# A change to a kernel

A Trainium2 kernel in Tile for eight cores. Each change is traced through the code before it is run; then its result is given, and at the end why.

## The inputs

From the reference program:

~~~python
D_MODEL = 1024
BATCH = 1
SEQ = 256
DEPTH = 2
GRID_W = 64
CTX_LEN = 256
N_EVEN = (DEPTH + 1) // 2
N_ODD = DEPTH // 2
MLA_HEADS = 8
MLA_NOPE = 64
MLA_ROPE = 32
MLA_V = 64
Q_LORA = 256
KV_LORA = 128
Q_BLOCK = 128
POOL_WINDOWS = (2, 4, 8, 16)
POOL_GROUP = 128
POOL_WIDTH = POOL_GROUP * len(POOL_WINDOWS)
RET_HEADS = 8
RET_DK = 128
RET_DV = 256
RET_CHUNK = 128
RET_QK_W = RET_HEADS * RET_DK
RET_V_W = RET_HEADS * RET_DV
D_FF = 4 * D_MODEL
ROPE_BASE = 10000.0
EPS = 1e-6
EVEN_IN = Q_LORA + KV_LORA + MLA_ROPE + POOL_WIDTH
EVEN_MIX = MLA_HEADS * MLA_V + POOL_WIDTH
ODD_IN = 2 * RET_QK_W + 2 * RET_V_W
ODD_MIX = RET_V_W
kernel_name = 'hybrid_mla_pool_retention_dit'
_drawn_inputs = setup_float32
def setup_float32(seed: int = 0) -> dict:
    key = jax.random.key(0)
    keys = jax.random.split(key, 22)
    def nrm(i, shape, scale=1.0):
        return jax.random.normal(keys[i], shape, jnp.float32) * scale
    def gain(i, shape):
        return 1.0 + nrm(i, shape, 0.02)
    D = D_MODEL
    return {
        'x': nrm(0, (BATCH, SEQ, D)),
        'c': nrm(1, (BATCH, D)),
        'ctx': nrm(2, (BATCH, CTX_LEN, D)),
        'c_ctx': nrm(3, (D,)),
        'w_ada': nrm(4, (DEPTH, D, 6 * D), 0.5 * D ** -0.5),
        'b_ada': nrm(5, (DEPTH, 6 * D), 0.02),
        'g_mix_pre': gain(6, (DEPTH, D)),
        'g_mix_post': gain(7, (DEPTH, D)),
        'g_ffn_pre': gain(8, (DEPTH, D)),
        'g_ffn_post': gain(9, (DEPTH, D)),
        'w_ffn_in': nrm(10, (DEPTH, D, D_FF), D ** -0.5),
        'w_ffn_out': nrm(11, (DEPTH, D_FF, D), D_FF ** -0.5),
        'w_in_even': nrm(12, (N_EVEN, D, EVEN_IN), D ** -0.5),
        'g_q_lora': gain(13, (N_EVEN, Q_LORA)),
        'g_kv_lora': gain(14, (N_EVEN, KV_LORA)),
        'w_uq': nrm(15, (N_EVEN, Q_LORA, MLA_HEADS * (MLA_NOPE + MLA_ROPE)), Q_LORA ** -0.5),
        'w_ukv': nrm(16, (N_EVEN, KV_LORA, MLA_HEADS * (MLA_NOPE + MLA_V)), KV_LORA ** -0.5),
        'w_pool': nrm(17, (N_EVEN, len(POOL_WINDOWS), POOL_GROUP, POOL_GROUP), POOL_GROUP ** -0.5),
        'pool_scale': gain(18, (N_EVEN, POOL_WIDTH)),
        'w_out_even': nrm(19, (N_EVEN, EVEN_MIX, D), EVEN_MIX ** -0.5),
        'w_in_odd': nrm(20, (N_ODD, D, ODD_IN), D ** -0.5),
        'w_out_odd': nrm(21, (N_ODD, ODD_MIX, D), ODD_MIX ** -0.5),
    }
def setup_float32(seed=0):
    import zlib
    import numpy as np
    out = dict(_drawn_inputs(seed))
    spreads = {}
    factors = {'g_mix_pre': 4.609,
     'g_mix_post': 6.765,
     'g_ffn_pre': 6.223,
     'g_ffn_post': 6.592,
     'g_q_lora': 8.0,
     'g_kv_lora': 8.0,
     'pool_scale': 8.0}
    for name, (base, spread) in spreads.items():
        noise = np.random.default_rng([zlib.crc32(name.encode()), seed]).standard_normal(out[name].shape)
        drawn = base * np.exp(spread * noise) if base else spread * noise
        out[name] = jnp.asarray(drawn.astype(out[name].dtype))
    for name, factor in factors.items():
        out[name] = (out[name] * factor).astype(out[name].dtype)
    return out
def setup_inputs():
    return {k: jnp.asarray(v).astype(jnp.bfloat16) for k, v in setup_float32(0).items()}
~~~

## The kernel

This version passes the check below.

~~~python
from contextlib import ExitStack
import ml_dtypes
import numpy as np
import concourse.bass as bass
from concourse import mybir
FP = mybir.dt.float32
BF = mybir.dt.bfloat16
ACT = mybir.ActivationFunctionType
ALU = mybir.AluOpType
AX = mybir.AxisListType
MESH = ("core_a", "core_b", "hbm")
GROUPS = [list(range(8))]
NP_BF = ml_dtypes.bfloat16
T = 32
EPS = 1e-6
def input_shard_spec():
    return {
        "x": (None, MESH, None),
        "ctx": (None, MESH, None),
        "c": (None, MESH),
        "c_ctx": (MESH,),
        "w_ada": (None, MESH, None),
        "w_ffn_in": (None, None, MESH),
        "w_ffn_out": (None, MESH, None),
        "w_out_odd": (None, MESH, None),
        "pool_scale": (None, MESH),
    }
def _angles(dim, n):
    half = dim // 2
    quarter = half // 2
    freqs = np.float32(10000.0) ** (-np.arange(0, half, 2, dtype=np.float32) / np.float32(half))
    tok = np.arange(n)
    pos = [(tok // 64).astype(np.float32), (tok % 64).astype(np.float32)]
    ang = np.concatenate([np.tile(p[:, None] * freqs[None, :], (1, 2)) for p in pos], axis=1)
    sign = np.tile(np.concatenate([-np.ones(quarter), np.ones(quarter)]), 2)
    return ang.astype(np.float64), sign
def _partner(dim):
    quarter = dim // 4
    return np.arange(dim) ^ quarter
def _tables():
    t = {}
    scale = (64 + 32) ** -0.5
    ang, sign = _angles(32, 256)
    cos, sin = np.cos(ang).T, (np.sin(ang) * sign).T
    tq = np.zeros((128, 512))
    tq[:64] = scale
    tq[64:96, :256] = cos * scale
    tq[96:, :256] = sin * scale
    tq[64:96, 256:] = scale
    swap = _partner(32)
    tkr = np.zeros((8, 128, 128))
    for r in range(8):
        own = slice(r * T, (r + 1) * T)
        tkr[r, :32, :T] = cos[:, own]
        tkr[r, :32, T:64] = 1.0
        tkr[r, :32, 64:64 + T] = sin[swap][:, own]
    dup = np.zeros((128, 128))
    for j in range(32):
        for dst in (64, 96):
            dup[j, dst + j] = 1.0
            dup[32 + j, dst + swap[j]] = 1.0
    t["ident"] = np.eye(128)
    band = np.zeros((8, 128, 2, 256))
    for r in range(8):
        w = (2, 4, 8, 16)[r // 2]
        m = np.zeros((256, 256))
        for o in range(256):
            lo, hi = max(o - w // 2, 0), min(o + w - w // 2, 256)
            m[lo:hi, o] += 1.0 / (hi - lo)
            m[o, o] -= 1.0
        band[r] = m.reshape(2, 128, 256).transpose(1, 0, 2)
    every = lambda a: np.broadcast_to(a, (8,) + a.shape)
    t["even"] = np.concatenate([tkr, every(dup), every(tq), band.reshape(8, 128, 512)], axis=2)
    ang, sign = _angles(128, 256)
    swap = _partner(128)
    rope = np.concatenate([np.cos(ang).T, (np.sin(ang) * sign).T[swap]], axis=1)
    perm = np.zeros((128, 128))
    perm[np.arange(128), swap] = 1.0
    logs = np.log1p(-np.exp2(-5.0 - np.arange(8, dtype=np.float64)))
    dec = np.zeros((8, 128, 4, 256))
    n = np.arange(256)
    for h in range(8):
        gf, gb = logs[h], logs[7 - h]
        l = np.arange(256)
        ctx = np.exp((n[None, :] + 1 + 255 - l[:, None]) * gf) + np.exp((256 - n[None, :] + l[:, None]) * gb)
        d = n[None, :] - l[:, None]
        lat = np.where(d >= 0, np.exp(np.maximum(d, 0) * gf), np.exp(np.maximum(-d, 0) * gb))
        full = np.concatenate([ctx, lat], axis=0) * 128 ** -0.5
        dec[h] = full.reshape(4, 128, 256).transpose(1, 0, 2)
    t["odd"] = np.concatenate([every(rope), every(perm), dec.reshape(8, 128, 1024)], axis=2)
    return {k: np.ascontiguousarray(v).astype(NP_BF) for k, v in t.items()}
def kernel(tc, ins, outs):
    nc = tc.nc
    V, S, P, SP, G = nc.vector, nc.scalar, nc.tensor, nc.sync, nc.gpsimd
    tab = {k: nc.inline_tensor(v, name=f"tab_{k}") for k, v in _tables().items()}
    pid = SP.partition_id()
    ET = mybir.EngineType
    SYNC = mybir.DependencyInfo(mybir.DependencyClass.Sync, mybir.DependencyReason.DATA)
    with ExitStack() as es:
        sb = es.enter_context(tc.sbuf_pool(name="sb", bufs=1))
        wk = es.enter_context(tc.sbuf_pool(name="wk", bufs=2))
        ps = es.enter_context(tc.psum_pool(name="ps", bufs=1))
        def tile(shape, dt, name):
            return sb.tile(shape, dt, name=name)
        def big(shape, dt=FP):
            return ps.tile(shape, dt, name="big", tag="big", bufs=6)
        def stat(shape, dt=FP):
            return ps.tile(shape, dt, name="stat", tag="stat", bufs=1)
        gate_on = [None]
        def load(t, src, eng=SP):
            i = eng.dma_start(out=t, in_=src)
            if gate_on[0] is not None:
                tc.add_manual_dep(i.ins, gate_on[0].ins.name, SYNC, reason="load window")
            return i
        HPART = ((0, 2), (2, 8))
        YPART = ((0, 4), (4, 6), (6, 8))
        bufs = {}
        def dest(name, shape, dt=BF):
            bufs[name] = tile(shape, dt, "r_" + name)
        dest("modA", [128, 8, 32], FP)
        dest("modB", [128, 8, 48], FP)
        dest("modC", [128, 8, 48], FP)
        dest("modD", [128, 8, 64], FP)
        dest("lora0", [128, 8, 128])
        dest("lora1", [128, 8, 128])
        dest("pool", [128, 8, 64])
        dest("y0lat", [128, 8, T])
        dest("y0ctx", [128, 8, T])
        for n in ("h0lat", "h0ctx", "h1lat", "h1ctx", "h2lat"):
            for i, (k0, k1) in enumerate(HPART):
                dest(n + str(i), [128, 8, (k1 - k0) * T])
        for n in ("f0lat", "f0ctx", "y1lat", "f1lat"):
            for i, (k0, k1) in enumerate(YPART):
                dest(n + str(i), [128, 8, (k1 - k0) * T])
        dest("fin", [128, 8, 256])
        names = list(bufs)
        cc = es.enter_context(
            tc.collective(replica_groups=GROUPS, shared_outs=[bufs[n][:] for n in names], sems=len(names))
        )
        sems = dict(zip(names, cc.sems))
        es.enter_context(tc.manual_schedule(engines={ET.PE, ET.Activation, ET.DVE, ET.SP, ET.Pool}))
        def gather(name, src):
            inc = cc.remote_dma_broadcast_einops(bufs[name][:], src, remote_sem=sems[name], repeat="R p f -> S p R f")
            cc.wait_inc(sems[name], inc, acquire=[bufs[name][:]])
        def alltoall(name, src):
            inc = cc.remote_dma_broadcast_einops(bufs[name][:], src, remote_sem=sems[name], rearrange="R p S f -> S p R f")
            cc.wait_inc(sems[name], inc, acquire=[bufs[name][:]])
        cpair = tile([128, 2], BF, "cpair")
        vec2 = tile([67, 128], BF, "vec2")
        vec1 = tile([96, 128], BF, "vec1")
        xin = tile([64, 1024], BF, "xin")
        ident = tile([128, 128], BF, "ident")
        load(cpair[:, 0:1], ins["c"][0].unsqueeze(1), S)
        load(cpair[:, 1:2], ins["c_ctx"][:].unsqueeze(1), S)
        S.preload_act_table_set("natural_log_exp_and_others")
        wada = [sb.tile([128, 6144], BF, name="wada0", tag="wada0"), None]
        load(wada[0][:, 0:2048], ins["w_ada"][0, :, 0:2048])
        load(xin[0:T, :], ins["x"][0])
        load(ident[:], tab["ident"][:, :])
        load(xin[T:64, :], ins["ctx"][0])
        win = sb.tile([128, 8, 928], BF, name="win", tag="win")
        wsrc = ins["w_in_even"][0].rearrange("(k p) n -> p k n", p=128)
        load(win[:, 0:4, 0:512], wsrc[:, 0:4, 0:512])
        load(win[:, 4:6, 0:512], wsrc[:, 4:6, 0:512])
        for i, g in enumerate(("g_mix_pre", "g_mix_post", "g_ffn_pre", "g_ffn_post")):
            load(vec2[16 * i:16 * i + 16, :], ins[g][:, :].rearrange("l (k p) -> (l k) p", p=128), G)
        load(vec2[64:66, :], ins["g_q_lora"][0].rearrange("(k p) -> k p", p=128), G)
        load(vec2[66:67, :], ins["g_kv_lora"][0:1, :], G)
        load(vec1[:], ins["b_ada"][:, :].rearrange("l (c p) -> (l c) p", p=128), S)
        eps = tile([128, 1], FP, "eps")
        V.memset(eps[:], EPS)
        ones = {}
        for n in (1024, 256, 128):
            ones[n] = tile([128, 128], BF, f"ones{n}")
            V.memset(ones[n][:], 1.0 / n)
        blank = tile([128, 512], BF, "blank")
        V.memset(blank[:], 0.0)
        lsrc = tile([128, 2, T, 2, 2], BF, "lsrc")
        V.memset(lsrc[:], 0.0)
        vv = tile([128, 4, 128], BF, "vv")
        V.memset(vv[:, :, 64:128], 0.0)
        pw = tile([128, 2, 2, 128], BF, "pw")
        V.memset(pw[:, :, :, 0:64], 0.0)
        wk2 = tile([128, 128], BF, "wk2")
        V.memset(wk2[:, 64:128], 0.0)
        psc_b = tile([128, 1], BF, "psc_b")
        V.memset(psc_b[0:64, :], 1.0)
        pwarm = ps.tile([128, 512], FP, name="pwarm", tag="pwarm", bufs=1)
        def warm(n, w=512):
            for _ in range(n):
                P.matmul(pwarm[:, 0:w], lhsT=blank[:, 0:128], rhs=blank[:, 0:w], start=True, stop=True)
        def rstd(dst, src_ps):
            lg = wk.tile([128, dst.free_size()], FP, name="lg", tag="lg%d" % dst.free_size())
            S.activation(lg[:], src_ps, ACT.Ln, bias=eps[:], scale=1.0)
            S.activation(dst, lg[:], ACT.Exp, scale=-0.5)
        warm(7)
        cond = tile([128, 2], BF, "cond")
        ce = tile([128, 2], FP, "ce")
        S.activation(ce[:], cpair[:], ACT.Exp, scale=-1.0)
        V.tensor_scalar_add(ce[:], ce[:], 1.0)
        V.reciprocal(ce[:], ce[:])
        V.tensor_mul(cond[:], ce[:], cpair[:])
        modT = [tile([128, 48, 2], FP, f"modT{l}") for l in range(2)]
        bT = tile([128, 96], FP, "bT")
        def ada_part(name, parts):
            n = sum(c1 - c0 for _, c0, c1 in parts)
            pm = big([128, n, 2])
            o = 0
            for l, c0, c1 in parts:
                for c in range(c0, c1):
                    P.matmul(pm[:, o, :], lhsT=wada[l][:, c * 128:(c + 1) * 128], rhs=cond[:], start=True, stop=True)
                    o += 1
            src = tile([128, n * 2], FP, "s_" + name)
            i = V.tensor_copy(src[:], pm[:].rearrange("p c s -> p (c s)"))
            gather(name, src[:])
            return i
        def ada_sum(name, parts):
            o = 0
            for l, c0, c1 in parts:
                m = modT[l][:, c0:c1, :]
                n = c1 - c0
                V.tensor_reduce(out=m.rearrange("p c s -> p (c s)"), in_=bufs[name][:, :, 2 * o:2 * (o + n)].rearrange("p r f -> p f r"), axis=AX.X, op=ALU.add)
                V.tensor_add(m, m, bT[:, 48 * l + c0:48 * l + c1].unsqueeze(2).to_broadcast([128, n, 2]))
                o += n
        def gain1(l, v, gi, name):
            a = tile([128, 8, 2], FP, name)
            V.scalar_tensor_tensor(out=a[:], in0=modT[l][:, 8 * v:8 * v + 8, :], scalar=1.0,
                                   in1=gT(gi, l).unsqueeze(2).to_broadcast([128, 8, 2]), op0=ALU.add, op1=ALU.mult)
            return a
        def gate(l, v, gi, name):
            a = tile([128, 8, 2], FP, name)
            V.tensor_mul(a[:], modT[l][:, 8 * v:8 * v + 8, :], gT(gi, l).unsqueeze(2).to_broadcast([128, 8, 2]))
            return a
        PA, PB, PC, PD = [(0, 0, 16)], [(0, 16, 40)], [(0, 40, 48), (1, 0, 16)], [(1, 16, 48)]
        gate_on[0] = ada_part("modA", PA)
        load(win[:, 6:8, 0:512], wsrc[:, 6:8, 0:512])
        even = tile([128, 1280], BF, "even")
        tabe = lambda a, b: tab["even"][bass.ds(pid, 1), :, a:b].rearrange("a p f -> (a p) f")
        load(even[:, 0:768], tabe(0, 768))
        tkr, dup, tq = even[:, 0:128], even[:, 128:256], even[:, 256:768]
        band = even[:, 768:1280].rearrange("p (c f) -> p c f", c=2)
        wq = tile([128, 2, 96], BF, "wq")
        load(wq[:], ins["w_uq"][0, :, bass.ds(pid * 96, 96)].rearrange("(k p) n -> p k n", p=128))
        wkv = tile([128, 128], BF, "wkv")
        load(wkv[:], ins["w_ukv"][0, :, bass.ds(pid * 128, 128)])
        load(win[:, :, 512:928], wsrc[:, :, 512:928])
        load(even[:, 768:1280], tabe(768, 1280))
        wpool = tile([128, 64], BF, "wpool")
        load(wpool[:], ins["w_pool"][0, bass.ds(pid // 2, 1), :, bass.ds((pid % 2) * 64, 64)].rearrange("a p f -> (a p) f"))
        load(wada[0][:, 2048:5120], ins["w_ada"][0, :, 2048:5120])
        px = big([128, 8, 64], BF)
        for k in range(8):
            P.transpose(px[:, k, :], xin[:, k * 128:(k + 1) * 128], ident[0:64, 0:64])
        res = [tile([128, 8, T], FP, f"res{s}") for s in range(2)]
        sqx = tile([128, 8, 64], BF, "sqx")
        S.activation(sqx[:], px[:], ACT.Square)
        pss = stat([128, 64])
        for k in range(8):
            P.matmul(pss[:], lhsT=ones[1024][:], rhs=sqx[:, k, :], start=k == 0, stop=k == 7)
        pv = stat([128, 164], BF)
        P.transpose(pv[:, 0:67], vec2[:], ident[0:67, 0:67])
        P.transpose(pv[:, 68:164], vec1[:], ident[0:96, 0:96])
        warm(8)
        rx = tile([128, 64], FP, "rx")
        rstd(rx[:], pss[:])
        vT = tile([128, 67], FP, "vT")
        gT = lambda i, l: vT[:, 16 * i + 8 * l:16 * i + 8 * l + 8]
        xh = sb.tile([128, 8, 64], FP, name="xh", tag="xh")
        V.tensor_mul(xh[:], px[:], rx[:].unsqueeze(1).to_broadcast([128, 8, 64]))
        V.tensor_copy(bT[:], pv[:, 68:164])
        V.tensor_copy(vT[:], pv[:, 0:67])
        for s in range(2):
            S.copy(res[s][:], px[:, :, s * T:(s + 1) * T])
        ada_sum("modA", PA)
        A = gain1(0, 1, 0, "A01")
        hb = tile([128, 8, 2, T], BF, "hb")
        ht = xh[:].rearrange("p k (s t) -> p k s t", s=2)
        bc = lambda t: t.unsqueeze(3).to_broadcast([128, 4, 2, T])
        for q in range(2):
            r = slice(4 * q, 4 * q + 4)
            V.tensor_mul(ht[:, r], ht[:, r], bc(A[:, r]))
            V.tensor_add(hb[:, r], ht[:, r], bc(modT[0][:, r, :]))
        pu = [big([128, n, 64]) for n in (3, 1, 4)]
        cols = [0, 128, 256, 384, 416, 544, 672, 800]
        def latent(m):
            i, o = (0, m) if m < 3 else (1, 0) if m == 3 else (2, m - 4)
            for k in range(8):
                P.matmul(pu[i][:, o, :], lhsT=win[:, k, cols[m]:cols[m] + 128], rhs=hb[:, k, :, :].rearrange("p s t -> p (s t)"), start=k == 0, stop=k == 7)
        for m in range(3):
            latent(m)
        squ = tile([128, 3, 64], BF, "squ")
        S.activation(squ[:], pu[0][:], ACT.Square)
        psu = stat([128, 2, 64])
        latent(3)
        for k in range(2):
            P.matmul(psu[:, 0, :], lhsT=ones[256][:], rhs=squ[:, k, :], start=k == 0, stop=k == 1)
        P.matmul(psu[:, 1, :], lhsT=ones[128][:], rhs=squ[:, 2, :], start=True, stop=True)
        ru = tile([128, 2, 64], FP, "ru")
        rstd(ru[:].rearrange("p a b -> p (a b)"), psu[:].rearrange("p a b -> p (a b)"))
        st = lambda a: a.rearrange("p (s t) -> p s t", s=2)
        ls = lambda c: lsrc[:, c // 2, :, :, c % 2].rearrange("p t s -> p s t")
        for q in range(2):
            V.tensor_mul(ls(1)[32 * q:32 * q + 32], st(pu[1][0:32, 0, :]), st(tkr[0:32, 64 * q:64 * q + 64]))
        wq2 = tile([128, 2, 128], BF, "wq2")
        for i, c in enumerate((2, 0, 1)):
            gate_on[0] = V.tensor_mul(ls((0, 2, 3)[i]), st(pu[0][:, c, :]), st(ru[:, c // 2, :]))
            if i != 1:
                n = i // 2
                gather(f"lora{n}", lsrc[:, n].rearrange("p t s c -> p (t s c)"))
        for m in range(4, 8):
            latent(m)
        load(psc_b[64:128, :], ins["pool_scale"][0].unsqueeze(1))
        wlast = sb.tile([128, 8192], BF, name="wfull", tag="wlast")
        wfull = wlast[:].rearrange("p (r n) -> p r n", r=8)
        def load_full(n, h):
            load(wfull[64 * h:64 * h + 64, :, 512 * n:512 * n + 512],
                 ins["w_out_even"][0, 512 * h:512 * h + 512, 512 * n:512 * n + 512].rearrange("(r p) n -> p r n", p=64))
        load_full(0, 0)
        V.tensor_scalar_mul(wk2[:, 0:64], wkv[:, 0:64], vT[:, 66:67])
        for k in range(2):
            V.tensor_scalar_mul(wq2[:, k, 0:96], wq[:, k, :], vT[:, 64 + k:65 + k])
        for h in range(2):
            for a in range(2):
                o = 96 + 16 * h + 8 * a
                i = 64 + 16 * h + 8 * (1 - a)
                V.tensor_copy(wq2[:, :, o:o + 8], wq2[:, :, i:i + 8])
        psrc = tile([128, 8, T, 2], BF, "psrc")
        for j in range(2):
            gate_on[0] = S.copy(psrc[:].rearrange("p (g j) t s -> p g j s t", j=2)[:, :, j],
                                pu[2][:].rearrange("p g (s t) -> p g s t", s=2))
        alltoall("pool", psrc[:].rearrange("p a t s -> p a (t s)"))
        wv2 = tile([128, 64], BF, "wv2")
        V.tensor_scalar_mul(wv2[:], wkv[:, 64:128], vT[:, 66:67])
        load_full(0, 1)
        load_full(1, 0)
        load_full(1, 1)
        wfi = [tile([128, 8, 512], BF, "wfi0"), None]
        wfo = [tile([128, 4, 1024], BF, "wfo0"), None]
        def load_in(l, h):
            load(wfi[l][:, :, 256 * h:256 * h + 256], ins["w_ffn_in"][l].rearrange("(k p) n -> p k n", p=128)[:, :, 256 * h:256 * h + 256])
        def load_out(l, h):
            load(wfo[l][:, 2 * h:2 * h + 2, :], ins["w_ffn_out"][l].rearrange("(k p) n -> p k n", p=128)[:, 2 * h:2 * h + 2, :])
        warm(3)
        lora = [bufs[f"lora{i}"][:].rearrange("p r (t s c) -> p (r t) s c", c=2, s=2) for i in range(2)]
        tokens = lambda c, s: lora[c // 2][:, :, s, c % 2]
        qT = [tile([128, 256], BF, f"qT{s}") for s in range(2)]
        kT = tile([128, 512], BF, "kT")
        def queries(s):
            pq = big([128, 256])
            for k in range(2):
                P.matmul(pq[:], lhsT=wq2[:, k, :], rhs=tokens(2 + k, s), start=k == 0, stop=k == 1)
            V.tensor_mul(qT[s][:], pq[:], tq[:, s * 256:(s + 1) * 256])
        def keys(i, s):
            pk = big([128, 256])
            P.matmul(pk[:], lhsT=wk2[:], rhs=tokens(0, s), start=True, stop=False)
            P.matmul(pk[:], lhsT=dup, rhs=tokens(1, s), start=False, stop=True)
            S.copy(kT[:, i * 256:(i + 1) * 256], pk[:])
        keys(0, 1)
        keys(1, 0)
        queries(0)
        queries(1)
        scL = [big([128, 512]) for j in range(2)]
        for j in range(2):
            P.matmul(scL[j][:], lhsT=qT[0][:, j * 128:(j + 1) * 128], rhs=kT[:], start=True, stop=True)
        pvv = big([128, 4, 64])
        for c in range(4):
            s, half = (1, c) if c < 2 else (0, c - 2)
            P.matmul(pvv[:, c, :], lhsT=lora[0][:, 128 * half:128 * half + 128, s, 0], rhs=wv2[:], start=True, stop=True)
        S.copy(vv[:, :, 0:64], pvv[:])
        pool = bufs["pool"][:].rearrange("p r (t s) -> p (r t) s", s=2)
        ppw = big([128, 2, 2, 64])
        for s in range(2):
            for half in range(2):
                P.matmul(ppw[:, s, half, :], lhsT=pool[:, 128 * half:128 * half + 128, s], rhs=wpool[:], start=True, stop=True)
        scC = big([128, 2, 256])
        for j in range(2):
            P.matmul(scC[:, j, :], lhsT=qT[1][:, j * 128:(j + 1) * 128], rhs=kT[:, 0:256], start=True, stop=True)
        el = [tile([128, 512], BF, f"e0{j}") for j in range(2)]
        dl = [tile([128, 1], FP, f"den0{j}") for j in range(2)]
        nl = [tile([128, 1], FP, f"nm0{j}") for j in range(2)]
        nc_ = tile([128, 2], FP, "nm1")
        ec = tile([128, 2, 256], BF, "e1")
        dc = tile([128, 2], FP, "den1")
        psc = tile([128, 1], FP, "psc")
        mixT = [tile([128, 256], BF, f"mixT{s}") for s in range(2)]
        ptL = tile([128, 4, 256], BF, "ptL")
        ptC = tile([128, 2, 256], BF, "ptC")
        def peak(j):
            V.tensor_reduce(out=nl[j][:], in_=scL[j][:], axis=AX.X, op=ALU.max, negate=True)
        def expo(j):
            S.activation(el[j][:], scL[j][:], ACT.Exp, bias=nl[j][:], accum_out=dl[j][:])
        def weigh(j):
            V.reciprocal(dl[j][:], dl[j][:])
            V.tensor_scalar_mul(el[j][:], el[j][:], dl[j][:])
        def turn(j):
            pt = big([128, 4, 128], BF)
            for c in range(4):
                P.transpose(pt[:, c, :], el[j][:, c * 128:(c + 1) * 128], ident[:])
            return pt
        peak(0)
        expo(0)
        peak(1)
        expo(1)
        S.copy(pw[:, :, :, 64:128], ppw[:])
        V.tensor_copy(psc[:], psc_b[:])
        weigh(0)
        weigh(1)
        warm(2)
        for j in range(2):
            pt = turn(j)
            V.tensor_copy(ptL[:, :, j * 128:(j + 1) * 128], pt[:])
        gate_on[0] = ada_part("modB", PB)
        V.tensor_reduce(out=nc_[:], in_=scC[:], axis=AX.X, op=ALU.max, negate=True)
        def mix(s, pt, nk):
            pmix = big([128, 256])
            for c in range(2):
                P.matmul(pmix[:], lhsT=pw[:, s, c, :], rhs=band[:, c, :], start=c == 0, stop=False)
            for c in range(nk):
                P.matmul(pmix[:], lhsT=vv[:, c, :], rhs=pt[:, c, :], start=False, stop=c == nk - 1)
            i = S.activation(mixT[s][:], pmix[:], ACT.Copy, scale=psc[:])
            alltoall(("y0lat", "y0ctx")[s], mixT[s][:].rearrange("p (a t) -> p a t", a=8))
            return i
        gate_on[0] = mix(0, ptL, 4)
        load_in(0, 0)
        load_in(0, 1)
        load(wada[0][:, 5120:6144], ins["w_ada"][0, :, 5120:6144])
        for j in range(2):
            S.activation(ec[:, j, :], scC[:, j, :], ACT.Exp, bias=nc_[:, j:j + 1], accum_out=dc[:, j:j + 1])
        V.reciprocal(dc[:], dc[:])
        for j in range(2):
            V.tensor_scalar_mul(ec[:, j, :], ec[:, j, :], dc[:, j:j + 1])
        def merge(name, half):
            py = big([128, 4, T])
            for i, (k0, k1) in enumerate(YPART):
                if k0 // 4 == half:
                    for r in range(8):
                        P.matmul(py[:, k0 - 4 * half:k1 - 4 * half, :].rearrange("p k t -> p (k t)"), lhsT=ident[:], rhs=bufs[name + str(i)][:, r, :], start=r == 0, stop=r == 7)
            return py
        def owned(name, half):
            py = big([128, 4, T])
            for m in range(4):
                for r in range(8):
                    P.matmul(py[:, m, :], lhsT=wfull[:, r, (4 * half + m) * 128:(4 * half + m + 1) * 128], rhs=bufs[name][:, r, :], start=r == 0, stop=r == 7)
            return py
        def mean_square(sq, name):
            p = stat([128, T])
            for k in range(8):
                P.matmul(p[:], lhsT=ones[1024][:], rhs=sq[:, k, :], start=k == 0, stop=k == 7)
            r = tile([128, T], FP, name)
            rstd(r[:], p[:])
            return r[:].unsqueeze(1).to_broadcast([128, 8, T])
        col = lambda t, s: t[:, :, s:s + 1].to_broadcast([128, 8, T])
        def chain(s, name, halves, gt, hname, a=None, b=None, token_major=False):
            z = wk.tile([128, 8, T], FP, name="z", tag="z")
            sq = wk.tile([128, 8, T], BF, name="sq", tag="sq")
            for i, half in enumerate(halves):
                py = half()
                o = slice(4 * i, 4 * i + 4)
                S.activation(sq[:, o], py[:], ACT.Square)
                V.tensor_mul(z[:, o], py[:], col(gt, s)[:, o])
                yield None
            r = mean_square(sq, "r" + name)
            yield None
            V.tensor_mul(z[:], z[:], r)
            if hname is None:
                xo = tile([128, 8, T], BF, "xo")
                V.tensor_add(xo[:], res[s][:], z[:])
                yield xo
                return
            V.tensor_add(res[s][:], res[s][:], z[:])
            u = wk.tile([128, 8, T], FP, name="u", tag="u")
            sq = wk.tile([128, 8, T], BF, name="sq", tag="sq")
            V.tensor_mul(sq[:], res[s][:], res[s][:])
            V.tensor_mul(u[:], res[s][:], col(a, s))
            yield None
            r = mean_square(sq, "r" + hname)
            yield None
            for n, (k0, k1) in enumerate(HPART):
                o = slice(k0, k1)
                h = tile([128, (k1 - k0) * T], BF, f"s_{hname}{n}")
                hv = h[:].rearrange("p (t k) -> p k t", k=k1 - k0) if token_major else h[:].rearrange("p (k t) -> p k t", k=k1 - k0)
                if b is None:
                    i = V.tensor_mul(hv, u[:, o], r[:, o])
                else:
                    V.tensor_mul(u[:, o], u[:, o], r[:, o])
                    i = V.tensor_add(hv, u[:, o], col(b, s)[:, o])
                gather(hname + str(n), h[:])
            yield i
        def part(parts, k):
            return next((i, k - k0, k1 - k0) for i, (k0, k1) in enumerate(parts) if k0 <= k < k1)
        def hview(name):
            def at(k):
                i, o, n = part(HPART, k)
                return bufs[name + str(i)][:].rearrange("p r (k t) -> p r k t", k=n)[:, :, o, :]
            return at
        def shift(l, bb, o):
            pb = stat([128, 4, 2])
            for c in range(4):
                for k in range(8):
                    P.matmul(pb[:, c, :], lhsT=wfi[l][:, k, c * 128:(c + 1) * 128], rhs=bb[:, k, :], start=k == 0, stop=k == 7)
            S.copy(o[:], pb[:])
        def outlet(name):
            src = [sb.tile([128, 8, k1 - k0, T], BF, name=f"s_{name}{i}", tag=f"s_part{i}", bufs=3) for i, (k0, k1) in enumerate(YPART)]
            def at(c, n=1):
                i, o, _ = part(YPART, c)
                return src[i][:, :, o, :] if n == 1 else src[i][:, :, o:o + n, :]
            def done(c):
                i, o, n = part(YPART, c)
                if o == n - 1:
                    alltoall(name + str(i), src[i][:].rearrange("p s j t -> p s (j t)"))
            at.done = done
            return at
        def project(name, w, rhs, nk, ahead=0):
            out = outlet(name)
            def mm(py, c, k0, k1):
                for k in range(k0, k1):
                    P.matmul(py[:], lhsT=w(k)[:, c * 128:(c + 1) * 128], rhs=rhs(k), start=k == 0, stop=k == nk - 1)
            pys = [big([128, 256]) for _ in range(ahead)]
            for c in range(ahead):
                mm(pys[c], c, 0, nk - 1)
            yield None
            for c in range(8):
                if c < ahead:
                    py = pys[c]
                    mm(py, c, nk - 1, nk)
                else:
                    py = big([128, 256])
                    mm(py, c, 0, nk)
                i = py[:].rearrange("p (s t) -> p s t", s=8)
                o = out(c)
                last = S.copy(o, i) if c % 2 else V.tensor_copy(o, i)
                out.done(c)
                yield last
        def ffn(l, s, hname, fname, bias):
            h = hview(hname)
            hid = sb.tile([128, 4, 256], BF, name=f"hid{l}{s}", tag="hid", bufs=2)
            phs = [big([128, 256]) for c in range(4)]
            def mm(c, k0, k1):
                for k in range(k0, k1):
                    P.matmul(phs[c][:], lhsT=wfi[l][:, k, c * 128:(c + 1) * 128], rhs=h(k), start=k == 0, stop=k == 7)
            for c in range(4):
                mm(c, 0, 2)
                yield None
            for c in range(4):
                ph = phs[c]
                mm(c, 2, 5)
                yield None
                mm(c, 5, 8)
                yield None
                rl = wk.tile([128, 256], BF, name="rl", tag="rl")
                S.activation(rl[:], ph[:], ACT.Relu, bias=bias[:, c, s:s + 1])
                V.tensor_mul(hid[:, c, :], rl[:], rl[:])
                yield None
            yield from project(fname, lambda k: wfo[l][:, k, :], lambda k: hid[:, k, :], 4, ahead=3)
        def run(g, n=99):
            last = None
            for _ in range(n):
                try:
                    last = next(g)
                except StopIteration:
                    break
            return last
        ada_sum("modB", PB)
        G01 = gate(0, 2, 1, "G01")
        A02 = gain1(0, 4, 2, "A02")
        B02 = tile([128, 8, 2], BF, "B02")
        V.tensor_copy(B02[:], modT[0][:, 24:32, :])
        gl = chain(0, "y0lat", [lambda h=h: owned("y0lat", h) for h in range(2)], G01, "h0lat", A02)
        run(gl, 2)
        ptc = big([128, 2, 2, 128], BF)
        for j in range(2):
            for c in range(2):
                P.transpose(ptc[:, c, j, :], ec[:, j, c * 128:(c + 1) * 128], ident[:])
        V.tensor_copy(ptC[:], ptc[:].rearrange("p c j t -> p c (j t)"))
        run(gl, 1)
        mix(1, ptC, 2)
        warm(2)
        run(gl, 2)
        gate_on[0] = run(gl, 1)
        load_out(0, 0)
        load_out(0, 1)
        wada[1] = sb.tile([128, 6144], BF, name="wada1", tag="win")
        load(wada[1][:, 0:2048], ins["w_ada"][1, :, 0:2048])
        gc = chain(1, "y0ctx", [lambda h=h: owned("y0ctx", h) for h in range(2)], G01, "h0ctx", A02)
        run(gc, 2)
        b02 = tile([128, 4, 2], FP, "b02")
        f = ffn(0, 0, "h0lat", "f0lat", b02)
        run(f, 1)
        run(gc, 1)
        run(f, 3)
        shift(0, B02, b02)
        run(gc, 1)
        run(f, 2)
        run(gc, 1)
        run(f, 3)
        gate_on[0] = run(gc)
        wodd = ins["w_in_odd"][0].rearrange("(k p) n -> p k n", p=128)
        wqk = tile([128, 2, 8, 128], BF, "wqk")
        load(wqk[:, 1], wodd[:, :, bass.ds(pid * 128 + 1024, 128)])
        load(wqk[:, 0], wodd[:, :, bass.ds(pid * 128, 128)])
        gate_on[0] = run(f)
        wlate = sb.tile([128, 6144], BF, name="wlate", tag="wada0")
        wv = tile([128, 8, 257], BF, "wv")
        wg = wlate[:, 0:2048].rearrange("p (k n) -> p k n", k=8)
        woo = wlate[:, 2048:4096].rearrange("p (k n) -> p k n", k=2)
        ada_part("modC", PC)
        load(wv[:, :, 0:256], wodd[:, :, bass.ds(pid * 256 + 2048, 256)])
        load(wg, wodd[:, :, bass.ds(pid * 256 + 4096, 256)])
        odd = tile([128, 1664], BF, "odd")
        load(odd[:], tab["odd"][bass.ds(pid, 1), :, :].rearrange("a p f -> (a p) f"))
        rope, perm = odd[:, 0:512].rearrange("p (c f) -> p c f", c=2), odd[:, 512:640]
        dec = odd[:, 640:1664].rearrange("p (c f) -> p c f", c=4)
        f = ffn(0, 1, "h0ctx", "f0ctx", b02)
        run(f, 4)
        ada_sum("modC", PC)
        G02 = gate(0, 5, 3, "G02")
        A11 = gain1(1, 1, 0, "A11")
        B11 = modT[1][:, 0:8, :]
        gl = chain(0, "f0lat", [lambda h=h: merge("f0lat", h) for h in range(2)], G02, "h1lat", A11, B11, token_major=True)
        run(gl, 2)
        run(f, 1)
        run(gl, 1)
        run(f, 1)
        run(gl, 1)
        run(f, 6)
        run(gl, 1)
        run(f, 3)
        run(gl, 1)
        run(f, 2)
        wvm = tile([128, 8], FP, "wvm")
        for k in range(8):
            gate_on[0] = run(f, 1)
            junk = wk.tile([128, 256], BF, name="junk", tag="rl")
            S.activation(junk[:], wv[:, k, 0:256], ACT.Copy, accum_out=wvm[:, k:k + 1])
        V.tensor_scalar_mul(wv[:, :, 256:257], wvm[:].unsqueeze(2), -1.0 / 256)
        load(wada[1][:, 2048:6144], ins["w_ada"][1, :, 2048:6144])
        load(woo, ins["w_out_odd"][0].rearrange("(k p) n -> p k n", p=128))
        wlast2 = sb.tile([128, 8192], BF, name="wlast2", tag="wlast")
        wfi[1] = wlast2[:, 0:4096].rearrange("p (k n) -> p k n", k=8)
        wfo[1] = wlast2[:, 4096:8192].rearrange("p (k n) -> p k n", k=4)
        def tview(name):
            def at(k):
                i, o, n = part(HPART, k)
                return bufs[name + str(i)][:].rearrange("p r (t k) -> p (r t) k", k=n)[:, :, o]
            return at
        hl, hc = tview("h1lat"), tview("h1ctx")
        vr = tile([128, 4, 256], BF, "vr")
        krT = tile([128, 512], BF, "krT")
        qrT = tile([128, 256], BF, "qrT")
        def value_mm(pv2, h, j, k0, k1):
            for k in range(k0, k1):
                P.matmul(pv2[:], lhsT=h(k)[:, 128 * j:128 * j + 128], rhs=wv[:, k, :], start=k == 0, stop=k == 7)
        def values(h, j, c):
            pv2 = big([128, 257])
            value_mm(pv2, h, j, 0, 8)
            centered(pv2, c)
        def centered(pv2, c):
            vm = wk.tile([128, 1], FP, name="vm", tag="vm")
            V.tensor_copy(vm[:], pv2[:, 256:257])
            S.activation(vr[:, c, :], pv2[:, 0:256], ACT.Identity, bias=vm[:])
        def raw_mm(pr, i, h, k0=0, k1=8):
            for k in range(k0, k1):
                P.matmul(pr[:], lhsT=wqk[:, i, k, :], rhs=h(k), start=k == 0, stop=k == 7)
        def spread(pr):
            t = wk.tile([128, 2, 256], BF, name="rt", tag="rt")
            V.tensor_mul(t[:], pr[:].unsqueeze(1).to_broadcast([128, 2, 256]), rope)
            return t
        def roped(t, dst):
            pr = big([128, 256])
            P.matmul(pr[:], lhsT=ident[:], rhs=t[:, 0, :], start=True, stop=False)
            P.matmul(pr[:], lhsT=perm, rhs=t[:, 1, :], start=False, stop=True)
            S.copy(dst, pr[:])
        pg = big([128, 2, 256])
        def gates(j):
            for k in range(8):
                P.matmul(pg[:, j, :], lhsT=wg[:, k, j * 128:(j + 1) * 128], rhs=hl(k), start=k == 0, stop=k == 7)
        prk = big([128, 256])
        raw_mm(prk, 1, hl)
        tk = spread(prk)
        gc = chain(1, "f0ctx", [lambda h=h: merge("f0ctx", h) for h in range(2)], G02, "h1ctx", A11, B11, token_major=True)
        run(gc, 2)
        prq = big([128, 256])
        raw_mm(prq, 0, hl, 0, 4)
        run(gc, 1)
        raw_mm(prq, 0, hl, 4, 8)
        roped(tk, krT[:, 256:512])
        gates(0)
        run(gc, 1)
        tq_ = spread(prq)
        run(gc, 1)
        gates(1)
        roped(tq_, qrT[:])
        gate_on[0] = run(gc)
        load_in(1, 0)
        load_in(1, 1)
        load_out(1, 0)
        load_out(1, 1)
        gs = tile([128, 2, 256], BF, "gs")
        ge = sb.tile([128, 2, 256], FP, name="ge", tag="ge")
        S.activation(ge[:], pg[:], ACT.Exp, scale=-1.0)
        V.tensor_scalar_min(ge[:], ge[:], 1e18)
        pr = tile([128, 4, 256], BF, "pr")
        values(hl, 0, 2)
        def scores(m):
            sc = big([128, 2, 256])
            for j in range(2):
                c = 2 * m + j
                P.matmul(sc[:, j, :], lhsT=krT[:, c * 128:(c + 1) * 128], rhs=qrT[:], start=True, stop=True)
            V.tensor_mul(pr[:, 2 * m:2 * m + 2, :], sc[:], dec[:, 2 * m:2 * m + 2, :])
        scores(1)
        values(hl, 1, 3)
        S.activation(ge[:], ge[:], ACT.Ln, bias=1.0)
        S.activation(ge[:], ge[:], ACT.Exp, scale=-1.0)
        V.tensor_mul(gs[:], pg[:], ge[:])
        ada_part("modD", PD)
        po = [big([128, 256]) for d in range(2)]
        def attend(d, c, start=False, stop=False):
            P.matmul(po[d][:], lhsT=vr[:, c, d * 128:(d + 1) * 128], rhs=pr[:, c, :], start=start, stop=stop)
        for d in range(2):
            attend(d, 2, start=True)
            attend(d, 3)
        pkc = big([128, 256])
        pvc = [big([128, 257]) for j in range(2)]
        raw_mm(pkc, 1, hc, 0, 2)
        for j in range(2):
            value_mm(pvc[j], hc, j, 0, 2)
        raw_mm(pkc, 1, hc, 2, 8)
        S.copy(krT[:, 0:256], pkc[:])
        value_mm(pvc[0], hc, 0, 2, 8)
        centered(pvc[0], 0)
        scores(0)
        value_mm(pvc[1], hc, 1, 2, 8)
        centered(pvc[1], 1)
        sqo = tile([128, 2, 256], BF, "sqo")
        og = tile([128, 2, 256], BF, "og")
        for d in range(2):
            attend(d, 0)
        for d in range(2):
            attend(d, 1, stop=True)
            S.activation(sqo[:, d, :], po[d][:], ACT.Square)
            V.tensor_mul(og[:, d, :], po[d][:], gs[:, d, :])
        pvar = stat([128, 256])
        for d in range(2):
            P.matmul(pvar[:], lhsT=ones[256][:], rhs=sqo[:, d, :], start=d == 0, stop=d == 1)
        ro = tile([128, 256], BF, "ro")
        rstd(ro[:], pvar[:])
        out = outlet("y1lat")
        yo = tile([128, 2, 256], BF, "yo")
        V.tensor_mul(yo[:], og[:], ro[:].unsqueeze(1).to_broadcast([128, 2, 256]))
        for f in range(2):
            py = big([128, 2, 256])
            for j in range(2):
                c = 2 * f + j
                for k in range(2):
                    P.matmul(py[:, j, :], lhsT=woo[:, k, c * 128:(c + 1) * 128], rhs=og[:, k, :], start=k == 0, stop=k == 1)
            V.tensor_mul(out(2 * f, 2).rearrange("p s j t -> p j s t"),
                         py[:].rearrange("p j (s t) -> p j s t", s=8),
                         ro[:].rearrange("p (s t) -> p s t", s=8).unsqueeze(1).to_broadcast([128, 2, 8, T]))
            out.done(2 * f + 1)
        warm(2)
        for c in range(4, 8):
            py = big([128, 256])
            for k in range(2):
                P.matmul(py[:], lhsT=woo[:, k, c * 128:(c + 1) * 128], rhs=yo[:, k, :], start=k == 0, stop=k == 1)
            S.copy(out(c), py[:].rearrange("p (s t) -> p s t", s=8))
            out.done(c)
        ada_sum("modD", PD)
        G11 = gate(1, 2, 1, "G11")
        A12 = gain1(1, 4, 2, "A12")
        G12 = gate(1, 5, 3, "G12")
        warm(3)
        B12 = tile([128, 8, 2], BF, "B12")
        V.tensor_copy(B12[:], modT[1][:, 24:32, :])
        b12 = tile([128, 4, 2], FP, "b12")
        shift(1, B12, b12)
        gl = chain(0, "y1lat", [lambda h=h: merge("y1lat", h) for h in range(2)], G11, "h2lat", A12)
        run(gl, 2)
        warm(2)
        run(gl, 1)
        warm(4)
        run(gl, 2)
        warm(8)
        run(gl, 1)
        run(ffn(1, 0, "h2lat", "f1lat", b12))
        warm(2)
        gl = chain(0, "f1lat", [lambda h=h: merge("f1lat", h) for h in range(2)], G12, None)
        run(gl, 3)
        warm(3)
        xo = run(gl, 1)
        pf = big([128, 2, 128], BF)
        for k in range(8):
            j, kk = k // 2, k % 2
            P.transpose(pf[32 * j:32 * j + 32, kk, :], xo[:, k, :], ident[:], tile_position=(0, 32 * j))
        fs = tile([128, 256], BF, "fs")
        V.tensor_copy(fs[:], pf[:].rearrange("p a b -> p (a b)"))
        gather("fin", fs[:])
        ov = outs[0][0].rearrange("(r t) (j f) -> j t r f", t=T, j=4)
        for j in range(4):
            (SP, S)[j % 2].dma_start(out=ov[j], in_=bufs["fin"][32 * j:32 * j + 32, :, :])
~~~

## The check

Each version is built for the chip and then run in the instruction-level simulator with its race detector on. The run must end, and the outputs must be finite and agree with the reference within bounds. A version can fail by a data race, a semaphore race, a deadlock, NaN or inf, wrong values, a read of memory that it has not written, or a refusal by the build. The simulator fills memory that was never written with NaN and refuses most reads of bytes that still belong to an earlier tile. Tile gives a tile its slot at its first write; tiles of one tag take their slots in the order in which the code first writes them, while other ready work may be reordered; a deadlock over slots is found when the kernel is built.

## Change 1, to the kernel above

~~~diff
--- before.py
+++ after.py
@@ -120,7 +120,8 @@
         dest("modA", [128, 8, 32], FP)
         dest("modB", [128, 8, 48], FP)
         dest("modC", [128, 8, 48], FP)
-        dest("modD", [128, 8, 64], FP)
+        dest("modD", [128, 8, 32], FP)
+        dest("modE", [128, 8, 32], FP)
         dest("lora0", [128, 8, 128])
         dest("lora1", [128, 8, 128])
         dest("pool", [128, 8, 64])
@@ -231,7 +232,7 @@
             a = tile([128, 8, 2], FP, name)
             V.tensor_mul(a[:], modT[l][:, 8 * v:8 * v + 8, :], gT(gi, l).unsqueeze(2).to_broadcast([128, 8, 2]))
             return a
-        PA, PB, PC, PD = [(0, 0, 16)], [(0, 16, 40)], [(0, 40, 48), (1, 0, 16)], [(1, 16, 48)]
+        PA, PB, PC, PD, PE = [(0, 0, 16)], [(0, 16, 40)], [(0, 40, 48), (1, 0, 16)], [(1, 16, 32)], [(1, 32, 48)]
         gate_on[0] = ada_part("modA", PA)
         load(win[:, 6:8, 0:512], wsrc[:, 6:8, 0:512])
         even = tile([128, 1280], BF, "even")
@@ -600,14 +601,15 @@
         load(wqk[:, 0], wodd[:, :, bass.ds(pid * 128, 128)])
         gate_on[0] = run(f)
         wlate = sb.tile([128, 6144], BF, name="wlate", tag="wada0")
-        wv = tile([128, 8, 257], BF, "wv")
+        wv = wlate[:, 4096:6144].rearrange("p (k n) -> p k n", k=8)
         wg = wlate[:, 0:2048].rearrange("p (k n) -> p k n", k=8)
         woo = wlate[:, 2048:4096].rearrange("p (k n) -> p k n", k=2)
         ada_part("modC", PC)
-        load(wv[:, :, 0:256], wodd[:, :, bass.ds(pid * 256 + 2048, 256)])
+        load(wv, wodd[:, :, bass.ds(pid * 256 + 2048, 256)])
         load(wg, wodd[:, :, bass.ds(pid * 256 + 4096, 256)])
         odd = tile([128, 1664], BF, "odd")
         load(odd[:], tab["odd"][bass.ds(pid, 1), :, :].rearrange("a p f -> (a p) f"))
+        load(wada[1][:, 2048:4096], ins["w_ada"][1, :, 2048:4096])
         rope, perm = odd[:, 0:512].rearrange("p (c f) -> p c f", c=2), odd[:, 512:640]
         dec = odd[:, 640:1664].rearrange("p (c f) -> p c f", c=4)
         f = ffn(0, 1, "h0ctx", "f0ctx", b02)
@@ -622,18 +624,25 @@
         run(gl, 1)
         run(f, 1)
         run(gl, 1)
-        run(f, 6)
+        wvm = tile([128, 8], FP, "wvm")
+        def wv_mean(k0, k1):
+            for k in range(k0, k1):
+                junk = wk.tile([128, 256], BF, name="junk", tag="junk")
+                S.activation(junk[:], wv[:, k, :], ACT.Copy, scale=-1.0 / 256, accum_out=wvm[:, k:k + 1])
+        run(f, 4)
+        wv_mean(0, 2)
+        run(f, 3)
+        wv_mean(2, 4)
+        run(f, 1)
         run(gl, 1)
-        run(f, 3)
+        run(f, 1)
         run(gl, 1)
-        run(f, 2)
-        wvm = tile([128, 8], FP, "wvm")
+        run(f, 1)
+        wv_mean(4, 8)
         for k in range(8):
             gate_on[0] = run(f, 1)
-            junk = wk.tile([128, 256], BF, name="junk", tag="rl")
-            S.activation(junk[:], wv[:, k, 0:256], ACT.Copy, accum_out=wvm[:, k:k + 1])
-        V.tensor_scalar_mul(wv[:, :, 256:257], wvm[:].unsqueeze(2), -1.0 / 256)
-        load(wada[1][:, 2048:6144], ins["w_ada"][1, :, 2048:6144])
+            V.tensor_scalar_add(wv[:, k, :], wv[:, k, :], wvm[:, k:k + 1])
+        load(wada[1][:, 4096:6144], ins["w_ada"][1, :, 4096:6144])
         load(woo, ins["w_out_odd"][0].rearrange("(k p) n -> p k n", p=128))
         wlast2 = sb.tile([128, 8192], BF, name="wlast2", tag="wlast")
         wfi[1] = wlast2[:, 0:4096].rearrange("p (k n) -> p k n", k=8)
@@ -651,13 +660,9 @@
             for k in range(k0, k1):
                 P.matmul(pv2[:], lhsT=h(k)[:, 128 * j:128 * j + 128], rhs=wv[:, k, :], start=k == 0, stop=k == 7)
         def values(h, j, c):
-            pv2 = big([128, 257])
+            pv2 = big([128, 256])
             value_mm(pv2, h, j, 0, 8)
-            centered(pv2, c)
-        def centered(pv2, c):
-            vm = wk.tile([128, 1], FP, name="vm", tag="vm")
-            V.tensor_copy(vm[:], pv2[:, 256:257])
-            S.activation(vr[:, c, :], pv2[:, 0:256], ACT.Identity, bias=vm[:])
+            S.copy(vr[:, c, :], pv2[:])
         def raw_mm(pr, i, h, k0=0, k1=8):
             for k in range(k0, k1):
                 P.matmul(pr[:], lhsT=wqk[:, i, k, :], rhs=h(k), start=k == 0, stop=k == 7)
@@ -667,9 +672,8 @@
             return t
         def roped(t, dst):
             pr = big([128, 256])
-            P.matmul(pr[:], lhsT=ident[:], rhs=t[:, 0, :], start=True, stop=False)
-            P.matmul(pr[:], lhsT=perm, rhs=t[:, 1, :], start=False, stop=True)
-            S.copy(dst, pr[:])
+            P.matmul(pr[:], lhsT=perm, rhs=t[:, 1, :], start=True, stop=True)
+            V.tensor_add(dst, pr[:], t[:, 0, :])
         pg = big([128, 2, 256])
         def gates(j):
             for k in range(8):
@@ -677,6 +681,7 @@
         prk = big([128, 256])
         raw_mm(prk, 1, hl)
         tk = spread(prk)
+        ada_part("modD", PD)
         gc = chain(1, "f0ctx", [lambda h=h: merge("f0ctx", h) for h in range(2)], G02, "h1ctx", A11, B11, token_major=True)
         run(gc, 2)
         prq = big([128, 256])
@@ -685,6 +690,7 @@
         raw_mm(prq, 0, hl, 4, 8)
         roped(tk, krT[:, 256:512])
         gates(0)
+        ada_part("modE", PE)
         run(gc, 1)
         tq_ = spread(prq)
         run(gc, 1)
@@ -712,7 +718,6 @@
         S.activation(ge[:], ge[:], ACT.Ln, bias=1.0)
         S.activation(ge[:], ge[:], ACT.Exp, scale=-1.0)
         V.tensor_mul(gs[:], pg[:], ge[:])
-        ada_part("modD", PD)
         po = [big([128, 256]) for d in range(2)]
         def attend(d, c, start=False, stop=False):
             P.matmul(po[d][:], lhsT=vr[:, c, d * 128:(d + 1) * 128], rhs=pr[:, c, :], start=start, stop=stop)
@@ -720,17 +725,17 @@
             attend(d, 2, start=True)
             attend(d, 3)
         pkc = big([128, 256])
-        pvc = [big([128, 257]) for j in range(2)]
+        pvc = [big([128, 256]) for j in range(2)]
         raw_mm(pkc, 1, hc, 0, 2)
         for j in range(2):
             value_mm(pvc[j], hc, j, 0, 2)
         raw_mm(pkc, 1, hc, 2, 8)
         S.copy(krT[:, 0:256], pkc[:])
         value_mm(pvc[0], hc, 0, 2, 8)
-        centered(pvc[0], 0)
+        S.copy(vr[:, 0, :], pvc[0][:])
         scores(0)
         value_mm(pvc[1], hc, 1, 2, 8)
-        centered(pvc[1], 1)
+        S.copy(vr[:, 1, :], pvc[1][:])
         sqo = tile([128, 2, 256], BF, "sqo")
         og = tile([128, 2, 256], BF, "og")
         for d in range(2):
@@ -765,19 +770,20 @@
             S.copy(out(c), py[:].rearrange("p (s t) -> p s t", s=8))
             out.done(c)
         ada_sum("modD", PD)
+        ada_sum("modE", PE)
         G11 = gate(1, 2, 1, "G11")
         A12 = gain1(1, 4, 2, "A12")
         G12 = gate(1, 5, 3, "G12")
-        warm(3)
         B12 = tile([128, 8, 2], BF, "B12")
         V.tensor_copy(B12[:], modT[1][:, 24:32, :])
         b12 = tile([128, 4, 2], FP, "b12")
-        shift(1, B12, b12)
+        warm(5)
         gl = chain(0, "y1lat", [lambda h=h: merge("y1lat", h) for h in range(2)], G11, "h2lat", A12)
         run(gl, 2)
         warm(2)
         run(gl, 1)
-        warm(4)
+        shift(1, B12, b12)
+        warm(2)
         run(gl, 2)
         warm(8)
         run(gl, 1)
~~~

### Trace

1. Hunks in order.
 - `dest("modD", [128, 8, 32], FP)` plus a new `modE` of the same shape. `names` and `cc.sems` grow by one.
 - PD is cut to (1,16,32) and PE is (1,32,48), a local name beside `ET.PE` and the engine alias `P`.
 - `wv` becomes columns 4096:6144 of `wlate` (tag wada0). Its load is whole, and wada[1] 2048:4096 is loaded early.
 - The f0ctx interleave is rewritten: `run(f, 6)`, `run(f, 3)`, `run(f, 2)` become other counts. `wv_mean` and tag junk are added, `wv` is centered in place, and the late load shrinks to 4096:6144.
 - `values` uses a [128,256] bank and `S.copy`; `centered` is gone.
 - `roped` uses one matmul plus `V.tensor_add`.
 - modD and modE parts move earlier and the old modD call is removed. `pvc` becomes 256 wide.
 - `ada_sum("modE", PE)` is added, `shift(1, ...)` moves later, and the warm counts change.

2. Do the modD/modE sizes agree? `ada_part` has n = 16 for each, so `src` is [128, 32], matching f = 32. `ada_sum` with o = 0 reads columns 0:32 and fills modT[1] 16:32, then 32:48. G11 reads 16:24, B12 24:32, A12 32:40 and G12 40:48, all after both sums. The count of names goes from 32 to 33; the Trainium skill's overview gives 256 hardware semaphores per core. `PE` does not disturb `ET.PE`, an attribute. This closes.

3. Weights for the moved parts. modD multiplies wada[1] columns 2048:4096, loaded after `load(odd[:], ...)` and well before `ada_part("modD", PD)`. modE multiplies 4096:6144, loaded after the k loop and before `ada_part("modE", PE)`. Both are traced as write, then read. The wada[1] tile already holds the win slot through its 0:2048 load, and the new ranges are disjoint. Closed.

4. Does `wv` in `wlate` overwrite live data? The ranges are wg 0:2048, woo 2048:4096, wv 4096:6144, each 2048 columns, with no overlap. The first write of `wlate` is now `load(wv, ...)`, which follows `ada_part("modC", PC)`, the last reader of wada0. That load waits for the modC matmuls. Those need wada[0] 5120:6144 and wada[1] 0:2048, both earlier on the SP queue, so no cycle forms. Closed.

5. Centering. `S.activation(junk[:], wv[:, k, :], ACT.Copy, scale=-1.0 / 256, accum_out=wvm[:, k:k + 1])` sums the fp32 results, giving minus the row mean. `V.tensor_scalar_add(wv[:, k, :], wv[:, k, :], wvm[:, k:k + 1])` subtracts it in place, on exactly the same bytes, with an fp32 [128,1] scalar. Then h @ wv has zero mean over the 256 columns, which is what the removed column 256 supplied. `wv_mean` covers 0:2, 2:4 and 4:8, so all eight entries are written before the adds.

6. Does the interleave still run the whole `f = ffn(0, 1, "h0ctx", "f0ctx", b02)`? Count its yields:
 - first loop `for c in range(4): mm(c, 0, 2); yield None`: 4;
 - second loop, three yields per c: 12, total 16;
 - `project`, `yield None` after the ahead matmuls: total 17;
 - `project`, one yield per c in 0..7: total 25.

7. Calls before the change: 4, 1, 1, 6, 3, 2 = 17, then the k loop gives 8, total 25. The eight trips were exactly c = 0..7.

8. Calls after the change: `run(f, 4)`, `run(f, 1)`, `run(f, 1)` = 6; then `run(f, 4)` = 10, `run(f, 3)` = 13, `run(f, 1)` = 14, `run(f, 1)` = 15, `run(f, 1)` = 16. The loop adds 8, giving 24. Trip k = 0 is yield 17, the `yield None` of `project`, so `gate_on[0]` is None there; no load is issued inside the loop. Trip k = 1 is c = 0, trip k = 4 is c = 3 and trip k = 7 is c = 6. The 25th step never comes.

9. Is there a later `run` on this generator? The next use of the name is `for f in range(2):`, which rebinds it, and `run(ffn(1, 0, ...))` is a fresh generator. So the code for c = 7 is not traced: not its matmuls, not its copy into `out(7)`, and not `out.done(7)`.

10. What did `out.done(7)` do? `part(YPART, 7)` gives i = 2, o = 1, n = 2, so `o == n - 1` holds and it issues `alltoall("f0ctx2", ...)`. For c = 6, o = 0, so nothing is sent. With c = 7 absent, neither the broadcast into `bufs["f0ctx2"]` nor its `cc.wait_inc(..., acquire=...)` exists, on any of the eight cores, since they share this program.

11. Who reads `bufs["f0ctx2"]`? `gc = chain(1, "f0ctx", ...)` with `run(gc, 2)` calls `merge("f0ctx", 1)`. For half 1 the parts (4,6) and (6,8) qualify, and i = 2 issues `rhs=bufs[name + str(i)][:, r, :]` for r = 0..7. `r_f0ctx2` is a bufs=1 tile under its own name, and nothing else in the kernel writes it. The matmul therefore reads bytes never written. The missing wait goes with the missing increment, so nothing hangs on that semaphore. If the read were let through, NaN would reach z, res[1] and h1ctx.

12. `roped`: `V.tensor_add(dst, pr[:], t[:, 0, :])` has one PSUM input and one SBUF input, within the one-PSUM-input rule the Trainium skill gives in its PSUM page. The output is bf16 in SBUF. The sum equals the former identity plus permutation accumulation. It closes.

13. PSUM slots: 6 big + 1 stat + 1 pwarm is 8 banks. At modE the live big tiles are pg, prq and pm; py has been drained. Later po x2, pkc, pvc x2 and one sc make 6, as before, with pg already read by `V.tensor_mul(gs[:], pg[:], ge[:])`. No new waiting cycle.

14. Moved `shift`: its stat tile follows the third chain step, whose mean_square bank is already read by `rstd`. `b12` is written before `ffn(1, 0, ...)` reads it. SBUF: the separate wv tile of 4112 bytes goes and the junk tag adds 2 x 512, so space falls.

15. Weighing. Splitting the modulation, the slot for wv, the centering and the rope sum all hold. The short count in steps 6 to 11 is certain on every schedule: the c = 7 step of f0ctx and its exchange are dropped, and `merge` reads `f0ctx2` without a writer. NaN downstream would be a consequence of that read, and wrong values come later still. The forecast is a failure by a read of memory never written.

Verdict before the run: it reads memory that it has not written, or goes out of bounds (chance of passing: 3 in 100).

### Result

The version read memory that it had not written, or went out of bounds.

~~~text
concourse.bass_interp.WorkerFailure: Worker process crashed during simulation: 3 (exit code 1), 4 (exit code 1), 5 (exit code 1), 6 (exit code 1), 8 (exit code 1)
Worker 3 raised RuntimeError: Attempt to read data for sbuf tensor r_f0ctx2_130 (id: 31) accessed memory that's uninitialized
(The other workers' errors are in this exception's `raised`, and on stderr.)
~~~

## Trying a fix

Steps 6 to 11 found this fault: the message's `r_f0ctx2_130` on worker 3 is the receive tile of `f0ctx2`, left unwritten because 24 of 25 steps run. The repair must supply one step before `wv_mean(4, 8)`, so the eight trips become c = 0 to 7 again.

~~~diff
--- before.py
+++ after.py
@@ -638,5 +638,5 @@
         run(f, 1)
         run(gl, 1)
-        run(f, 1)
+        run(f, 2)
         wv_mean(4, 8)
         for k in range(8):
~~~

The calls now sum to 4+1+1+4+3+1+1+2+8 = 25, so `out.done(7)` sends `f0ctx2` and `merge` waits for it. The gate of the late loads becomes the copy of c = 7, as before the change. No tag or semaphore is added. What remains is a fault hidden behind the first one: the earlier modD and modE parts, the bf16 centering of `wv`, or the moved `shift`. Their order and slots recount cleanly, so a pass is likely. Chance of passing: 88 in 100.

The patched version passed the check.

The pass confirms that 17 steps and then eight reach c = 7; it does not test the hunks singly, and the patched version was not run on a chip. The patch cures the fault and gives up no part of the change. "The repair must supply one step before `wv_mean(4, 8)`" is too strict: a further `run(f, 1)` after the k loop, ahead of `merge`, would also send `f0ctx2`.

## Why change 1 failed

The rule that decides the case is the check's refusal to read memory never written; the missing writer follows from the code. Before the change, 4+1+1+6+3+2 = 17 steps and then 8 brought `f` to its last yield. A chip would be harmed too (not run): chunks 6 and 7 of the context FFN output would be whatever SBUF held, and they feed `h1ctx`.

The trace in hindsight. The forecast was right, and by the real cause. Steps 6 to 8 decided it with the count, and steps 9 to 11 carried it to the unwritten read.

The patched version keeps the `wv` slot, the in-place centering, the `roped` sum and the modD/modE split.

To carry over. When a change re-splits the `run(f, n)` calls that drive a generator by hand, sum all the calls against its yields. Then check that the last step, which here sends the final part, is still reached before its buffer is read.
